# A change to a kernel

A Trainium2 kernel in Tile. Each change is traced through the code before it is run; then its result is given, and at the end why.

## The inputs

From the reference program:

~~~python
D_MODEL = 1024
BATCH = 1
SEQ = 512
DEPTH = 2
N_MIXERS = 2
N_HEADS = 16
HEAD_DIM = 64
ATTN_WIDTH = N_HEADS * HEAD_DIM
A_KV_HEADS = 2
A_WINDOW = 128
B_KV_HEADS = 2
CMP_BLOCK = 32
CMP_STRIDE = 16
CMP_HIDDEN = 256
SEL_BLOCK = 64
SEL_TOPK = 16
SEL_LOCAL = 2
B_WINDOW = 512
REL_BUCKETS = 32
REL_MAX_DIST = 1024
D_FF = -(-(8 * D_MODEL) // (3 * 256)) * 256
BLOCK_Q = 128
SEL_QCHUNK = 64
RMS_EPS = 1e-6
NEG_INF = -1e30
FORCE_SCORE = 1e6
N_A_LAYERS = (DEPTH + 1) // 2
N_B_LAYERS = DEPTH // 2
A_QKV_WIDTH = ATTN_WIDTH + 2 * A_KV_HEADS * HEAD_DIM
B_IN_WIDTH = ATTN_WIDTH + 6 * B_KV_HEADS * HEAD_DIM + 3 * N_HEADS
CHUNK = 64
LN_EPS = 1e-5
GMLP_HEADS = 4
GMLP_WIDTH = D_MODEL
GMLP_HEAD_DIM = GMLP_WIDTH // GMLP_HEADS
GMLP_BLOCK = 128
POOL_WINDOWS = (2, 4, 8, 16)
POOL_GROUPS = len(POOL_WINDOWS)
POOL_WIDTH = D_MODEL
POOL_GROUP_DIM = POOL_WIDTH // POOL_GROUPS
EVEN_IN = 3 * GMLP_WIDTH + 2 * POOL_WIDTH
EVEN_MIX = GMLP_WIDTH + POOL_WIDTH
MLA_HEADS = 16
def setup_inputs(seed=0):
    out = dict(first_inputs(seed))
    for name, value in second_inputs(seed + 1).items():
        if name != "x":
            out[name + "_2"] = value
    return out
def setup_inputs(seed=0):
    import zlib
    import numpy as np
    out = dict(_drawn_inputs(seed))
    spreads = {}
    factors = {'attn_norm': 4.768,
     'a_b_qkv': 5.39,
     'a_sinks': 8.0,
     'b_cmp_pos': 4.253,
     'ada_b_2': 8.0,
     'gmlp_norm_g_2': 8.0,
     'gmlp_norm_b_2': 8.0,
     'gmlp_bs_2': 8.0,
     'pool_b_2': 8.0,
     'pool_scale_2': 4.446,
     'mla_q_norm_g_2': 8.0,
     'mla_kv_norm_g_2': 8.0}
    for name, (base, spread) in spreads.items():
        noise = np.random.default_rng([zlib.crc32(name.encode()), seed]).standard_normal(out[name].shape)
        drawn = base * np.exp(spread * noise) if base else spread * noise
        out[name] = jnp.asarray(drawn.astype(out[name].dtype))
    for name, factor in factors.items():
        out[name] = (out[name] * factor).astype(out[name].dtype)
    return out
~~~

## The kernel

This version passes the check below. Parts that the changes do not touch are left out, as marked.

~~~python
import math
from itertools import chain
from contextlib import ExitStack
import numpy as np
import concourse.bass as bass
import concourse.tile as tile
from concourse import mybir
F32 = mybir.dt.float32
F32R = mybir.dt.float32r
I32 = mybir.dt.int32
AF = mybir.ActivationFunctionType
ALU = mybir.AluOpType
AX = mybir.AxisListType
PSUM = bass.MemoryType.PSUM
P = 128
S = 512
D = 1024
KD_ = D // P
H = 16
DH = 64
FF = 2816
NFF = FF // P
BIG = 1e30
RMS_EPS = 1e-6
LN_EPS = 1e-5
ALPHA = 4.0 ** 0.25
MLA_SCALE = 192 ** -0.5
def t5_bucket(n):
    n = np.maximum(n, 0)
    nf = np.maximum(n, 1).astype(np.float32)
    big = 16 + (np.log(nf / np.float32(16)) / np.float32(math.log(64)) * np.float32(16)).astype(np.int32)
    return np.where(n < 16, n, np.minimum(big, 31))
def shape_constants():
    def onehot(dist, valid):
        t = np.zeros((64, dist.size), np.float32)
        t[np.where(valid, t5_bucket(dist), 32), np.arange(dist.size)] = 1.0
        return t
# ... lines 38 to 40 left out
    return {"ident": np.eye(P, dtype=np.float32), "onehot": np.ascontiguousarray(oh),
            "sign": np.ascontiguousarray(np.repeat(np.array(
                [[-1, 1, -1, 1], [-1, 1, 1, -1]], np.float32).T, 32, axis=0)),
            "freq": np.ascontiguousarray(np.tile(
# ... lines 45 to 49 left out
class Net:
    def __init__(self, tc, I, out, dbg=None, stop=None):
        self.tc, self.nc, self.I, self.out = tc, tc.nc, I, out
        self.dbg = dbg or {}
        self.stop = stop
        self.n = 0
        self.flip = 0
        self.filler = None
        self.put_off = []
    def nm(self, s):
        self.n += 1
        return f"{s}_{self.n}"
    def keep(self, n):
        self.used += n
        return self.lasting[:, self.used - n:self.used]
    def mm(self):
        return self.psum.tile([P, S], F32, tag="mm", bufs=4, name=self.nm("mm"))
    def gg(self):
        return self.psum.tile([P, S], F32, tag="gg", bufs=2, name=self.nm("gg"))
    def tr(self):
        return self.psum.tile([P, S], F32, tag="tr", bufs=2, name=self.nm("tr"))
    def pv(self):
        return self.psum.tile([P, S], F32, tag="pv", bufs=1, name=self.nm("pv"))
    def pair(self, dt=F32R, shape=(P, 2, S)):
        return self.slots.tile(list(shape), dt, tag="pair", bufs=30, name=self.nm("pair"))
    def quarter(self, dt, shape=(P, 2, S)):
        return self.res.tile(list(shape), dt, tag="x", bufs=4, name=self.nm("x"))
    def residual(self):
        t = [self.quarter(F32) for _ in range(4)]
        return [t[j // 2][:, j % 2] for j in range(KD_)]
    def wk(self, dt=F32):
        return self.work.tile([P, S], dt, tag="wk", bufs=6, name=self.nm("wk"))
    def ow(self):
        return self.attn.tile([P, 2, P], F32, tag="ow", bufs=4, name=self.nm("ow"))
    def es(self):
        t = self.phase.tile([P, 10 * P], F32, tag="es", bufs=2, name=self.nm("es"))
        return t[:, 9 * P:], t[:, 7 * P:9 * P], t[:, 4 * P:7 * P], t[:, :4 * P]
    def pt2(self):
        return self.work.tile([P, 2, S], F32R, tag="pt", bufs=3, name=self.nm("pt"))
    def cw(self):
        return self.attn.tile([P, P], F32, tag="cw", bufs=6, name=self.nm("cw"))
    def pt(self):
        return self.work.tile([P, 2, S], F32R, tag="pt", bufs=3, name=self.nm("pt"))
    def col(self, n, dt=F32):
        return self.small.tile([P, n], dt, tag=f"col{n}", bufs=8, name=self.nm("col"))
    def raw(self):
        return self.wraw.tile([P, 1024], F32, tag="raw", bufs=3, name=self.nm("raw"))
    def split(self, raw, n, extra=False):
        nc = self.nc
        if extra:
            hi, lo = self.pair(F32R, (P, 1024)), self.pair(F32R, (P, 1024))
        else:
            hi = self.whi.tile([P, 1024], F32R, tag="hi", bufs=3, name=self.nm("hi"))
            lo = self.wlo.tile([P, 1024], F32R, tag="lo", bufs=3, name=self.nm("lo"))
        nc.scalar.copy(hi[:, :n], raw[:, :n])
        nc.vector.tensor_sub(lo[:, :n], raw[:, :n], hi[:, :n].bitcast(F32))
        return hi, lo
    def slab(self, w, row, nk, pieces, width=None, extra=False):
        nc = self.nc
        W = w.shape[-1]
# ... lines 110 to 134 left out
    def gemm(self, *args, **kw):
        for _ in self.gemm_steps(*args, **kw):
            pass
# ... lines 138 to 159 left out
    def later(self, keep=0):
        while len(self.put_off) > keep:
            self.put_off.pop(0)()
    def gemm_halves(self, w, row, x, groups, emit):
        nc = self.nc
        sl, ps = [], []
# ... lines 166 to 193 left out
                        sl.append(self.slab(w, row + k0 * P, kk, pieces))
                    hi, lo = sl[k0 // 4]
                    for k in range(kk):
                        xh, xl = x[k0 + k]
                        a, b = hi[:, k, m * P:(m + 1) * P], lo[:, k, m * P:(m + 1) * P]
                        first, last = k0 + k == 0, k0 + k == nk - 1
                        nc.tensor.matmul(ps, lhsT=a, rhs=xh, start=first, stop=False)
                        nc.tensor.matmul(ps, lhsT=a, rhs=xl, start=False, stop=False)
                        nc.tensor.matmul(ps, lhsT=b, rhs=xh, start=False, stop=last)
                    if k0 + kk == nk:
                        emit(2 * gi + m, ps)
                    yield
    def tok_part(self, ps, x, i, hi, lo, k0, kk, nk):
        nc = self.nc
        for k in range(kk):
            xh, xl = (t[:, i * P:(i + 1) * P] for t in x[k0 + k])
            first, last = k0 + k == 0, k0 + k == nk - 1
            nc.tensor.matmul(ps, lhsT=xh, rhs=hi[:, k], start=first, stop=False)
            nc.tensor.matmul(ps, lhsT=xh, rhs=lo[:, k], start=False, stop=False)
            nc.tensor.matmul(ps, lhsT=xl, rhs=hi[:, k], start=False, stop=last)
    def gemm_tok(self, w, row, col, x, ngroups, emit, stagger=1):
        nk = len(x)
        ns = -(-nk // 4)
        size = [min(4, nk - 4 * s) for s in range(ns)]
        banks = lambda g: (self.gg, self.tr, self.tr, self.mm) if g % 2 else (self.mm, self.mm, self.mm, self.pv)
        for g in range(ngroups - stagger):
            ps = [b()[:, :256] for b in banks(g)]
            for s in range(ns):
                hi, lo = self.slab(w, row + 4 * s * P, size[s], [(col + 256 * g, 256)])
                for i in range(4):
                    self.tok_part(ps[i], x, i, hi, lo, 4 * s, size[s], nk)
            for i in range(4):
                emit(g, i, ps[i])
        last = range(ngroups - stagger, ngroups)
        sl = {}
        for g in last:
            for s in range(ns):
                sl[g, s] = self.slab(w, row + 4 * s * P, size[s], [(col + 256 * g, 256)], extra=len(sl) >= 3)
        for i in range(4):
            for g in last:
                ps = banks(g)[i]()[:, :256]
                for s in range(ns):
                    self.tok_part(ps, x, i, *sl[g, s], 4 * s, size[s], nk)
                emit(g, i, ps)
            self.later(2)
    def tok_steps(self, w, row, col, x, ngroups, emit, bank):
        for g in range(ngroups):
            sl = [self.slab(w, row + 4 * s * P, 4, [(col + 256 * g, 256)]) for s in range(2)]
            for i in range(4):
                ps = bank()[:, :256]
                for s in range(2):
                    self.tok_part(ps, x, i, *sl[s], 4 * s, 4, 8)
                    if s:
                        emit(g, i, ps)
                    yield
    def rsqrt_cols(self, v, n, eps):
        nc = self.nc
        r, t = self.col(n), self.col(n)
        nc.scalar.activation(r, v, AF.Sqrt, bias=eps, scale=1.0)
        nc.vector.reciprocal(r, r)
        nc.vector.scalar_tensor_tensor(t, v, eps, r, op0=ALU.add, op1=ALU.mult)
        nc.vector.tensor_mul(t, t, r)
        nc.vector.tensor_scalar(t, t, -0.5, 1.5, op0=ALU.mult, op1=ALU.add)
        nc.vector.tensor_mul(r, r, t)
        return r
    def hilo(self, hi, lo, src, pool=False):
        self.nc.scalar.copy(hi, src)
        (self.nc.gpsimd if pool else self.nc.vector).tensor_sub(lo, src, hi.bitcast(F32))
    def square_sum(self, j, x):
        nc = self.nc
        if j == 0:
            self.acc = self.work.tile([P, S], F32, tag="acc", bufs=1, name=self.nm("acc"))
            nc.scalar.activation(self.acc, x, AF.Square)
        else:
            t = self.wk()
            nc.scalar.activation(t, x, AF.Square)
            nc.vector.tensor_add(self.acc, self.acc, t)
    def mean_square(self, ones):
        nc = self.nc
        ps = self.tr()
        for i in range(4):
            nc.tensor.matmul(ps[:, 2 * i:2 * i + 2], lhsT=self.acc[:, i * P:(i + 1) * P], rhs=ones,
                             start=True, stop=True)
        v = self.col(4)
        nc.vector.tensor_copy(v, ps[:, 0:8:2])
        return v
    def rms_scale(self, v, eps):
        nc = self.nc
        v = self.rsqrt_cols(v, 4, eps)
        ps = self.tr()
        for i in range(4):
            nc.tensor.transpose(ps[:, i * P:(i + 1) * P], v[:, i:i + 1].to_broadcast([P, P]), self.ident)
        r = self.work.tile([P, S], F32, tag="r", bufs=1, name=self.nm("r"))
        nc.scalar.copy(r, ps)
        return r
    def scaled(self, gcol):
        nc = self.nc
        res = []
        for j in range(0, KD_, 2):
            hi, lo = self.pair(), self.pair()
            for i in range(2):
                x = self.X[j + i]
                g = gcol(j + i)
                nc.scalar.activation(hi[:, i], x, AF.Copy, scale=g)
                nc.vector.scalar_tensor_tensor(lo[:, i], x, g, hi[:, i].bitcast(F32),
                                               op0=ALU.mult, op1=ALU.subtract)
                res.append((hi[:, i], lo[:, i]))
        return res
    def dump(self, name, tiles):
        if name in self.dbg:
            for j, t in enumerate(tiles):
                self.nc.sync.dma_start(self.dbg[name][j], t)
    def setup(self):
        nc, I = self.nc, self.I
        self.ident = self.keep(P)
        nc.sync.dma_start(self.ident, I["ident"])
        xq = [self.pair(F32, (P, 4, 256)) for _ in range(4)]
        a = I["x"]
        for c in range(4):
            nc.sync.dma_start(xq[c], bass.AP(tensor=a.tensor, offset=a.offset + 256 * c,
                                             ap=[[D, P], [P * D, 4], [1, 256]]))
        rows = self.wk()[:, :P]
        nc.gpsimd.memset(rows, 0.0)
        at = 0
        self.c1 = {}
        for name, n in (("attn_norm", 16), ("a_b_qkv", 10), ("a_b_o", 8), ("ffn_norm", 16),
                        ("final_norm", 8), ("c_2", 8), ("b_cmp_pos", 32)):
            a = I[name]
            nc.scalar.dma_start(rows[at:at + n], bass.AP(tensor=a.tensor, offset=a.offset,
                                                         ap=[[P, n], [1, P]]))
            self.c1[name] = at
            at += n
        a = I["a_sinks"]
        self.nsink = self.keep(H)
        nc.scalar.dma_start(self.nsink, bass.AP(tensor=a.tensor, offset=a.offset, ap=[[0, P], [1, H]]))
        rel = self.wk()[:64, :P]
        nc.gpsimd.memset(rel, 0.0)
        nc.scalar.dma_start(rel[:32, :H], I["rel_table"])
        nc.vector.tensor_scalar_mul(rel[:32, :H], rel[:32, :H], -1.0)
        nc.vector.memset(rel[32:33, :H], BIG)
        oh = self.pair(F32, (P, 1024))
        nc.scalar.dma_start(oh[:64], I["onehot"])
        self.valid = self.keep(1)
        nc.scalar.dma_start(self.valid, I["valid"])
        ps = self.tr()
        nc.tensor.transpose(ps[:, :P], rows, self.ident)
        self.cols1 = self.keep(P)
        nc.vector.tensor_copy(self.cols1, ps[:, :P])
        for j in range(KD_):
            ps = self.tr()
            for i in range(4):
                nc.tensor.transpose(ps[:, i * P:(i + 1) * P], xq[j // 2][:, i, j % 2 * P:j % 2 * P + P], self.ident)
            nc.vector.tensor_copy(self.X[j], ps)
        squares = self.col(16)
        for c in range(4):
            t = self.wk()
            for i in range(4):
                nc.scalar.activation(t[:, :256], xq[c][:, i], AF.Square,
                                     accum_out=squares[:, 4 * i + c:4 * i + c + 1])
        self.ms = self.col(4)
        nc.vector.tensor_reduce(out=self.ms, in_=squares.rearrange("p (i c) -> p i c", i=4), op=ALU.add, axis=AX.X)
        nc.vector.tensor_scalar_mul(self.ms, self.ms, 1.0 / D)
        self.ones_d = self.keep(2)
        nc.gpsimd.memset(self.ones_d, 1.0 / D)
        self.unit = self.keep(2)
        nc.gpsimd.memset(self.unit, 1.0)
        self.eps_rms = self.keep(1)
        nc.gpsimd.memset(self.eps_rms, RMS_EPS)
        self.one = self.keep(1)
        nc.gpsimd.memset(self.one, 1.0)
        self.nb8 = self.keep(8)
        b0 = self.c1["a_b_qkv"]
        nc.vector.tensor_scalar_mul(self.nb8, self.cols1[:, b0:b0 + 8], -0.125)
        nc.vector.tensor_scalar_mul(self.nsink, self.nsink, -1.0)
        lin = self.pair(F32, (P, 1024))
        for hf in range(2):
            ps = self.tr()
            nc.tensor.matmul(ps, lhsT=rel, rhs=oh[:64, hf * S:(hf + 1) * S], start=True, stop=True)
            nc.vector.tensor_copy(lin[:H, hf * S:(hf + 1) * S], ps[:H])
        self.lin = self.dram.tile([H, 1024], F32, name="lin_bias")
        nc.gpsimd.dma_start(self.lin, lin[:H])
        self.skew(0, 384)
    def skew(self, base, width):
        t = self.dram.tile([H, P, width], F32, name=f"skew{base}")
        self.skewed = t
        for h in range(0, H, 4):
            for i in range(4):
                self.nc.gpsimd.dma_start(t[h + i], bass.AP(tensor=self.lin.tensor,
                                                           offset=self.lin.offset + (h + i) * 1024 + base,
                                                           ap=[[0, P], [1, width]]))
    def more_constants(self):
        nc, I = self.nc, self.I
        self.eps_ln = self.keep(1)
        nc.gpsimd.memset(self.eps_ln, LN_EPS)
        self.ones = self.round_all[:, 1]
        nc.gpsimd.memset(self.ones.bitcast(F32), 1.0)
        rows = self.wk()[:, :P]
        nc.gpsimd.memset(rows, 0.0)
        at = 0
        for name, n in (("ada_b_2", 48), ("ln_g_2", 8), ("ln_b_2", 8), ("pool_b_2", 8), ("pool_scale_2", 8),
                        ("mla_q_norm_g_2", 2), ("mla_kv_norm_g_2", 1), ("gmlp_norm_g_2", 2),
                        ("gmlp_norm_b_2", 2)):
            a = I[name]
            nc.scalar.dma_start(rows[at:at + n], bass.AP(tensor=a.tensor, offset=a.offset,
                                                         ap=[[P, n], [1, P]]))
            self.c1[name] = at + P
            at += n
        ps = self.tr()
        nc.tensor.transpose(ps[:, :P], rows, self.ident)
        self.cols2 = self.keep(P)
        nc.vector.tensor_copy(self.cols2, ps[:, :P])
    def cols(self, name, n):
        o = self.c1[name]
        t = self.cols2 if o >= P else self.cols1
        return t[:, o % P:o % P + n]
    def col1(self, name, j):
        return self.cols(name, j + 1)[:, j:j + 1]
    def bias_tiles(self, g4, width):
        n = 1024 // width
        W = width + P
        res = []
        for h in range(4 * g4, 4 * g4 + 4, n):
            t = self.pair(F32, (P, n, width))
            for i in range(n):
                self.nc.gpsimd.dma_start(t[:, i], bass.AP(tensor=self.skewed.tensor,
                                                        offset=self.skewed.offset + (h + i) * P * W + P - 1,
                                                        ap=[[W - 1, P], [1, width]]))
            res.append(t)
        return res
    def fill(self, n=1):
        for _ in range(n):
            if self.filler is not None and next(self.filler, self) is self:
                self.filler = None
        self.put_off = []
    def pipeline(self, items, front, back, ahead, every=1, tail=1):
        q = []
        for n, it in enumerate(items):
            if n % every == 0:
                self.fill()
            q.append((front(*it), it))
            if len(q) > ahead:
                x, j = q.pop(0)
                back(x, *j)
        for x, j in q:
            self.fill(tail)
            back(x, *j)
        self.fill(99)
    def more(self, steps):
        first = self.filler
        self.filler = chain(first, steps) if first is not None else steps
    def q_pair(self, ps, r, bcol):
        nc = self.nc
        q = self.wk()
        nc.vector.scalar_tensor_tensor(q, ps, -0.125, r, op0=ALU.mult, op1=ALU.mult)
        t = self.pair()
        for i in range(2):
            a, b = i * DH, (1 - i) * DH
            src = q[a:a + DH]
            hi = t[a:a + DH, i]
            lo = t[b:b + DH, i]
            if bcol is None:
                nc.scalar.copy(hi, src)
                nc.vector.tensor_sub(lo, src, hi.bitcast(F32))
            else:
                bc = bcol[a:a + DH]
                nc.scalar.activation(hi, src, AF.Identity, bias=bc, scale=1.0)
                nc.vector.scalar_tensor_tensor(lo, src, bc, hi.bitcast(F32),
                                               op0=ALU.add, op1=ALU.subtract)
        return t
    def k_dup(self, k, dest):
        nc = self.nc
        for v in range(2):
            a, b = v * DH, (1 - v) * DH
            hi, lo = dest[v]
            src = k[a:a + DH]
            nc.scalar.copy(hi[a:a + DH], src)
            nc.scalar.copy(hi[b:b + DH], src)
            nc.vector.tensor_sub(lo[a:a + DH], src, hi[a:a + DH].bitcast(F32))
            nc.vector.tensor_sub(lo[b:b + DH], src, hi[a:a + DH].bitcast(F32))
        return dest
    def v_tok(self, v):
        nc = self.nc
        ps = self.tr()
        for i in range(4):
            nc.tensor.transpose(ps[:, i * P:(i + 1) * P], v[:, i * P:(i + 1) * P], self.ident)
        p3 = ps.rearrange("p (t v d) -> p t v d", t=4, v=2)
        t = self.pair(F32R, (P, 4, 2, P))
        for i in range(2):
            nc.scalar.copy(t[:, :, i, :DH], p3[:, :, i])
            nc.vector.tensor_sub(t[:, :, i, DH:], p3[:, :, i], t[:, :, i, :DH].bitcast(F32))
        return t
    def softmax_unit(self, q, kd, bias, boff, nkeys, k0, qb, init, ps_=None):
        nc = self.nc
        mn, sm = self.col(4), self.col(4)
        es = []
        w = max(nkeys, 256)
        for i in range(4):
            if i % (1024 // w if w != 384 else 2) == 0:
                buf = self.pair(F32, (P, 1024))
            ps = self.mm()
            lhs = q[i // 2][:, i % 2, qb * P:(qb + 1) * P]
            nc.tensor.matmul(ps[:, :nkeys], lhsT=lhs, rhs=kd[0][:, k0:k0 + nkeys], start=True, stop=False)
            nc.tensor.matmul(ps[:, :nkeys], lhsT=lhs, rhs=kd[1][:, k0:k0 + nkeys], start=False, stop=True)
            at = i % (1024 // w if w != 384 else 2) * w
            e = buf[:, at:at + w]
            nc.vector.tensor_tensor_reduce(out=e[:, :nkeys], in0=ps[:, :nkeys],
                                           in1=bias[i // (4 // len(bias))][:, i % (4 // len(bias)), boff:boff + nkeys],
                                           op0=ALU.add, op1=ALU.min, scale=1.0, scalar=init(i),
                                           accum_out=mn[:, i:i + 1])
            nc.scalar.activation(e[:, :nkeys], e[:, :nkeys], AF.Exp, bias=mn[:, i:i + 1], scale=-1.0,
                                 accum_out=sm[:, i:i + 1])
            es.append(e)
        return es, mn, sm
    def transposed(self, es, k0):
        nc = self.nc
        tr = self.tr()
        for i in range(4):
            nc.tensor.transpose(tr[:, i * P:(i + 1) * P], es[i][:, k0:k0 + P], self.ident)
        t = self.pt()
        self.hilo(t[:, 0], t[:, 1], tr)
        return t
    def heads_out(self, pv, oh, ol, qb):
        nc = self.nc
        o2, o = self.ow(), self.ow()
        p4 = pv.rearrange("p (h q) -> p h q", h=4)
        nc.scalar.copy(o2[:DH], p4[DH:, ::2])
        nc.scalar.copy(o2[DH:], p4[:DH, 1::2])
        nc.vector.tensor_add(o[:DH], p4[:DH, ::2], o2[:DH])
        nc.vector.tensor_add(o[DH:], p4[DH:, 1::2], o2[DH:])
        b = slice(qb * P, (qb + 1) * P)
        nc.scalar.copy(oh[:, :, b], o)
        nc.gpsimd.tensor_sub(ol[:, :, b], o, oh[:, :, b].bitcast(F32))
    def layer_a(self):
        nc, I = self.nc, self.I
        r = self.rms_scale(self.ms, self.eps_rms)
        xg = self.scaled(lambda j: self.col1("attn_norm", j))
        q = [None] * 8
        w = I["a_w_qkv"]
        w = bass.AP(tensor=w.tensor, offset=w.offset, ap=[[1280, 1024], [1, 1280]])
        kv = {}
        def emit(gi, ps):
            if gi == 0:
                for n, m in (("k", 0), ("v", 1)):
                    t, t2 = self.wk(), self.wk()
                    nc.vector.tensor_mul(t, ps[m], r)
                    nc.scalar.activation(t2, t, AF.Identity, bias=self.col1("a_b_qkv", 8 + m), scale=1.0)
                    if n == "k":
                        kp = [self.pair() for _ in range(2)]
                        kv[n] = self.k_dup(t2, [(p[:, 0], p[:, 1]) for p in kp])
                    else:
                        kv[n] = self.v_tok(t2)
                return
            for m in range(2):
                emit_q(m, ps[m])
        def emit_q(j, ps):
            q[j] = self.q_pair(ps, r, self.nb8[:, j:j + 1])
        groups = [[(1024, 256)]] + [[(256 * i, 256)] for i in range(4)]
        self.gemm(w, 0, xg, groups[:2], emit)
        self.filler = self.narrow_steps(w, 0, xg, groups[2:], lambda j, ps: emit_q(j + 2, ps), self.gg)
        kd, vs = kv["k"], kv["v"]
        o, state = [], {}
        def front(g4, qb):
            v = g4 // 2
            if qb == 0:
                state["bias"] = self.bias_tiles(g4, 256)
            k0 = max(qb - 1, 0) * P
            nk = min(qb + 1, 2) * P
            es, mn, sm = self.softmax_unit(q[2 * g4:2 * g4 + 2], kd[v], state["bias"], 256 - nk, nk, k0, qb,
                                           lambda i: self.nsink[:, 4 * g4 + i:4 * g4 + i + 1])
            d, den = self.col(4), self.col(4)
            nc.vector.tensor_sub(d, mn, self.nsink[:, 4 * g4:4 * g4 + 4])
            nc.scalar.activation(d, d, AF.Exp)
            nc.vector.tensor_add(den, sm, d)
            nc.vector.reciprocal(den, den)
            for i in range(4):
                nc.gpsimd.tensor_scalar(es[i][:, :nk], es[i][:, :nk], den[:, i:i + 1], self.one,
                                        op0=ALU.mult, op1=ALU.mult)
            return es
        def back(es, g4, qb):
            v = g4 // 2
            k0 = max(qb - 1, 0)
            n = min(qb + 1, 2)
            if qb == 0:
                state["o"] = (self.pair(), self.pair())
                o.extend((state["o"][0][:, i], state["o"][1][:, i]) for i in range(2))
            pv = self.pv()
            for kt in range(n):
                t = self.transposed(es, kt * P)
                for p in range(2):
                    nc.tensor.matmul(pv, lhsT=vs[:, k0 + kt, v], rhs=t[:, p],
                                     start=(kt == 0 and p == 0), stop=(kt == n - 1 and p == 1))
            self.heads_out(pv, *state["o"], qb)
            if (g4, qb) == (1, 3):
                self.more(self.narrow_steps(wo, 0, o[:4], [[(256 * i, 256)] for i in range(4)], emit_half, self.gg))
        def emit_half(j, ps):
            nc.vector.scalar_tensor_tensor(self.X[j], ps, self.col1("a_b_o", j), self.X[j],
                                           op0=ALU.add, op1=ALU.add)
        wo = I["a_w_o"]
        wo = bass.AP(tensor=wo.tensor, offset=wo.offset, ap=[[1024, 1024], [1, 1024]])
        self.pipeline([(g4, qb) for g4 in range(4) for qb in range(4)], front, back, 2, 1, 2)
        def emit_o(gi, ps):
            for m in range(2):
                j = 2 * gi + m
                nc.vector.tensor_add(self.X[j], ps[m], self.X[j])
                self.square_sum(j, self.X[j])
        self.gemm(wo, 512, o[4:], [[(256 * i, 256)] for i in range(4)], emit_o)
    def ada_start(self, layer):
        nc = self.nc
        if layer == 0:
            self.cond = self.keep(8)
            nc.scalar.activation(self.cond, self.cols("c_2", 8), AF.Silu)
            self.mod = [self.keep(24) for _ in range(2)]
            self.rows = self.dram.tile([6, D], F32, name="rows")
        self.ada = [self.pair(F32, (P, 1024)) for _ in range(3)]
        self.ada_todo = [(layer, k, c) for k in range(8) for c in range(3)]
    def ada_step(self, n=1):
        nc = self.nc
        a = self.I["ada_w_2"]
        for _ in range(n):
            if not self.ada_todo:
                return
            layer, k, c = self.ada_todo.pop(0)
            raw = self.work.tile([P, 1024], F32, tag="ada", bufs=1, name=self.nm("raw"))
            nc.sync.dma_start(raw, bass.AP(tensor=a.tensor, offset=a.offset + (layer * D + k * P) * 3 * D + c * D,
                                           ap=[[3 * D, P], [1, D]]))
            t = self.ada[c]
            if k == 0:
                nc.vector.tensor_scalar_mul(t, raw, self.cond[:, :1])
            else:
                nc.vector.scalar_tensor_tensor(t, raw, self.cond[:, k:k + 1], t, op0=ALU.mult, op1=ALU.add)
    def ada_finish(self, layer):
        nc = self.nc
        self.ada_step(24)
        ps = self.tr()
# ... lines 628 to 644 left out
        ps = self.tr()
        nc.tensor.transpose(ps[:n, :P], c[:, :n], self.ident)
        t = self.wk()
        nc.vector.tensor_copy(t[:n, :P], ps[:n, :P])
        nc.gpsimd.dma_start(self.rows[layer:layer + n // 8].rearrange("r (j p) -> (r j) p", p=P), t[:n, :P])
    def row(self, a, off, n=D):
        t = self.pair(F32, (P, 1024))
        self.nc.sync.dma_start(t[:, :n], bass.AP(tensor=a.tensor, offset=a.offset + off, ap=[[0, P], [1, n]]))
        return t
    def ffn(self, layer):
        nc, I = self.nc, self.I
        r = self.rms_scale(self.mean_square(self.ones_d), self.eps_rms)
        xg = self.scaled(lambda j: self.col1("ffn_norm", 8 * layer + j))
        wg = I["ffn_w_gu"]
        wg = bass.AP(tensor=wg.tensor, offset=wg.offset + layer * D * 2 * FF, ap=[[2 * FF, D], [1, 2 * FF]])
# ... lines 660 to 663 left out
        for half in range(2):
            hs = []
            cur = {}
            def emit(gi, ps):
                t1, t2 = self.wk(), self.wk()
                nc.vector.tensor_mul(t1, ps[0], r)
                nc.scalar.activation(t1, t1, AF.Silu)
                nc.vector.tensor_mul(t2, ps[1], r)
                nc.vector.tensor_mul(t2, t2, t1)
                t = self.pair()
                self.hilo(t[:, 0], t[:, 1], t2)
                hs.append((t[:, 0], t[:, 1]))
                self.ada_step(2 if gi == 0 else 1)
            self.gemm(wg, 0, xg, [[((half * nh + i) * P, P), (FF + (half * nh + i) * P, P)] for i in range(nh)],
                      emit)
            def emit_d(gi, ps):
                for m in range(2):
                    j = 2 * gi + m
                    nc.vector.tensor_add(self.X[j], ps[m], self.X[j])
                    if half:
                        self.square_sum(j, self.X[j])
                if half and gi == 0:
                    self.ada_finish(layer)
            self.gemm(wd, half * nh * P, hs, [[(256 * i, 256)] for i in range(4)], emit_d)
    def compress_in(self, i, src):
# ... lines 689 to 693 left out
        for par in range(2):
            for v in range(2):
                b = v * DH
                pos = (self.cols1 if par == v else self.posx)
                p0 = po if par == v else 16 * i
                for jh in range(2):
# ... lines 700 to 709 left out
    def compress(self, i, fs):
# ... lines 711 to 713 left out
        ps = self.pv()
# ... lines 715 to 724 left out
        tr = self.tr()
        for k in range(2):
            nc.tensor.transpose(tr[:, k * DH:(k + 1) * DH], u[:DH, k * P:(k + 1) * P], self.ident[:DH, :DH])
        hT = self.pt()
        self.hilo(hT[:, 0, :P], hT[:, 1, :P], tr[:, :P])
# ... lines 730 to 737 left out
        ps = self.pv()
# ... lines 739 to 746 left out
    def layer_b(self):
        nc, I = self.nc, self.I
        r = self.rms_scale(self.mean_square(self.ones_d), self.eps_rms)
        xg = self.scaled(lambda j: self.col1("attn_norm", 8 + j))
        kept = self.dram.tile([KD_, P, S], F32, name="residual")
        for j in range(KD_):
            nc.sync.dma_start(kept[j], self.X[j])
        w = I["b_w_in"]
        w = bass.AP(tensor=w.tensor, offset=w.offset, ap=[[1840, 1024], [1, 1840]])
        po = self.c1["b_cmp_pos"]
        self.posx = self.keep(32)
        nc.vector.tensor_copy(self.posx[:DH], self.cols1[DH:, po:po + 32])
        nc.vector.tensor_copy(self.posx[DH:], self.cols1[:DH, po:po + 32])
        gates = self.keep(192).rearrange("p (t c) -> p t c", t=4)
        kc = self.round_all[:, 2].rearrange("p (n v c) -> p n v c", n=2, v=2)
        cmp_in = self.attn.tile([P, S], F32, name="cmp_in")
# ... lines 763 to 767 left out
        def emit(gi, ps):
# ... lines 769 to 782 left out
            elif gi == 3:
# ... lines 784 to 786 left out
                for i in range(4):
                    nc.tensor.transpose(tr[:, i * P:(i + 1) * P], t[:, i * P:(i + 1) * P], self.ident)
                nc.scalar.activation(gates, tr.rearrange("p (t c) -> p t c", t=4)[:, :, :48], AF.Exp, scale=-1.0)
                g2 = gates.rearrange("p t c -> p (t c)")
# ... lines 791 to 798 left out
        def emit_q(j, ps):
            q[j] = self.q_pair(ps, r, None)
        def blocks(m):
# ... lines 802 to 808 left out
            else:
                tr = self.tr()
                for v in range(2):
                    d = self.wk()
                    d3 = d[:DH, :P].rearrange("p (n c) -> p n c", n=4)
                    nc.vector.tensor_copy(d3, u[:, None, v * 32:(v + 1) * 32].to_broadcast([DH, 4, 32]))
                    nc.tensor.transpose(tr[:, v * DH:(v + 1) * DH], d[:DH, :P], self.ident[:DH, :DH])
                t3 = tr[:, :P].rearrange("p (v d) -> p v d", v=2)
                for i in range(4):
# ... lines 818 to 821 left out
        groups += [[(256 * i, 256)] for i in range(4)]
        self.gemm(w, 0, xg, groups[:6], emit)
        self.filler = self.narrow_steps(w, 0, xg, groups[6:], lambda j, ps: emit_q(j + 4, ps), self.gg)
        o, state = [], {}
        gate = lambda g4, qb, br, i: gates[:, qb, 3 * (4 * g4 + i) + br:3 * (4 * g4 + i) + br + 1]
        def compressed(g4):
            v = g4 // 2
# ... lines 829 to 856 left out
        def front(g4, qb, br):
# ... lines 858 to 866 left out
            es, mn, sm = self.softmax_unit(q[2 * g4:2 * g4 + 2], kd[br][v], bias, S - nk, nk, 0, qb,
                                           lambda i: 3e38)
            den = self.col(4)
            nc.vector.reciprocal(den, sm)
# ... lines 871 to 874 left out
        def back(es, g4, qb, br):
            v = g4 // 2
            if br == 0:
                tr = self.tr()
                for i in range(4):
                    nc.tensor.transpose(tr[:, i * P:(i + 1) * P], es[:, i * P:(i + 1) * P], self.ident)
                t = state["cmp", g4] = self.pair()
                self.hilo(t[:, 0], t[:, 1], tr)
# ... lines 883 to 907 left out
        self.X = self.residual()
        for j in range(KD_):
            nc.sync.dma_start(self.X[j], kept[j])
        w = I["b_w_o"]
        w = bass.AP(tensor=w.tensor, offset=w.offset, ap=[[1024, 1024], [1, 1024]])
        def emit_o(gi, ps):
            for m in range(2):
                j = 2 * gi + m
                nc.vector.tensor_add(self.X[j], ps[m], self.X[j])
                self.square_sum(j, self.X[j])
        self.gemm(w, 0, o, [[(256 * i, 256)] for i in range(4)], emit_o)
    def final_norm(self):
# ... lines 920 to 924 left out
        h = []
        for j in range(KD_):
            if j % 2 == 0:
                hi, lo = self.pair(), self.pair()
# ... lines 929 to 933 left out
            h.append((a, b))
        for j in range(KD_):
            nc.vector.scalar_tensor_tensor(self.X[j], self.X[j], self.col1("final_norm", j), r,
                                           op0=ALU.mult, op1=ALU.mult)
            nc.gpsimd.dma_start(self.kept[j], self.X[j])
        return h
    def mean_scale(self, stats):
        mv = self.col(2)
        self.nc.vector.bn_aggr(mv, stats)
        return mv[:, :1], self.rsqrt_cols(mv[:, 1:2], 1, self.eps_ln)
    def gmlp_tables(self):
# ... lines 945 to 949 left out
        tr = self.tr()
        for h in range(4):
            nc.tensor.transpose(tr[:, h * P:(h + 1) * P], ws[:, h], self.ident)
        self.wT = self.pair()
        self.hilo(self.wT[:, 0], self.wT[:, 1], tr)
        bs = self.row(I["gmlp_bs_2"], 0, S)
        ps = self.tr()
        nc.tensor.matmul(ps, lhsT=self.ones, rhs=self.wT[:, 0], start=True, stop=False)
        nc.tensor.matmul(ps, lhsT=self.ones, rhs=self.wT[:, 1], start=False, stop=True)
        self.gT = self.pair(F32, (P, 8, P))
        for h in range(4):
            for d in range(2):
                nc.vector.scalar_tensor_tensor(self.gT[:, 2 * h + d], ps[:, h * P:(h + 1) * P],
                                               self.col1("gmlp_norm_b_2", d), bs[:, h * P:(h + 1) * P],
                                               op0=ALU.mult, op1=ALU.add)
    def pooled(self, g, xp):
# ... lines 966 to 979 left out
    def padded(self, eng, src):
        t = self.phase.tile([P, 16 + S], F32, tag="pad", bufs=3, name=self.nm("pad"))
        eng.tensor_scalar(t[:, :16], src, 0.0, 0.0, op0=ALU.min, op1=ALU.max)
        return t
    def layer_even(self):
        nc, I = self.nc, self.I
        self.gmlp_tables()
        self.edge = self.phase.tile([P, 4, 16], F32, name="edge")
        a = I["edge"]
        nc.scalar.dma_start(self.edge, bass.AP(tensor=a.tensor, offset=a.offset, ap=[[0, P], [16, 4], [1, 16]]))
        self.kept = self.dram.tile([KD_, P, S], F32, name="residual2")
# ... lines 991 to 1011 left out
        def spatial(j):
# ... lines 1013 to 1023 left out
            nc.vector.scalar_tensor_tensor(
                sv.rearrange("p (b t) -> p b t", b=4), ps.rearrange("p (b t) -> p b t", b=4),
                self.col1("gmlp_norm_g_2", d), self.gT[:, j, None, :].to_broadcast([P, 4, P]),
                op0=ALU.mult, op1=ALU.add)
            return sv
        svs = {}
        def emit_a(j, ps):
            if j % 2 == 0:
                svs[j], svs[j + 1] = spatial(j), spatial(j + 1)
            t1, t2 = self.wk(), self.wk()
            nc.scalar.activation(t1, ps[1], AF.Silu)
            nc.vector.tensor_mul(t2, ps[0], svs[j])
            nc.gpsimd.tensor_mul(t2, t2, t1)
            t = self.pair()
            self.hilo(t[:, 0], t[:, 1], t2)
            ab.append((t[:, 0], t[:, 1]))
# ... lines 1040 to 1044 left out
        def emit_b(j, ps):
# ... lines 1046 to 1055 left out
            def emit_p(_, ps2):
                for m in range(2):
                    jj = 2 * g + m
                    t = self.wk()
                    nc.scalar.activation(t, ps2[m], AF.Identity, scale=self.col1("pool_scale_2", jj),
                                         bias=pbs[:, jj:jj + 1])
                    nc.vector.tensor_mul(t, t, zs[jj])
                    u = self.pair()
                    self.hilo(u[:, 0], u[:, 1], t)
                    ab.append((u[:, 0], u[:, 1]))
            self.gemm(wpg, 0, pl[2 * g:2 * g + 2], [[(0, 256)]], emit_p)
        self.gemm(w, 0, h, [[(3 * D + j * P, P), (4 * D + j * P, P)] for j in range(8)], emit_b)
        self.X = self.residual()
        for j in range(KD_):
            nc.sync.dma_start(self.X[j], self.kept[j])
        xt = [self.pair(F32, (P, 1024)) for _ in range(4)]
        for i in range(4):
            for jh in range(2):
                tr = self.tr()
                for j in range(4):
                    nc.tensor.transpose(tr[:, j * P:(j + 1) * P], self.X[4 * jh + j][:, i * P:(i + 1) * P],
                                        self.ident)
                nc.scalar.activation(xt[i][:, jh * S:(jh + 1) * S], tr, AF.Copy, scale=ALPHA)
        gate = self.row(self.rows, 0)
        rows = [self.row(self.rows, (2 + n) * D) for n in range(2)]
        kept = self.dram.tile([4, P, D], F32, name="residual3")
        h = [(self.quarter(F32R), self.pair()) for _ in range(4)]
        wo = I["e_w_out_2"]
        wo = bass.AP(tensor=wo.tensor, offset=wo.offset, ap=[[D, 2 * D], [1, D]])
        stats = [self.small.tile([P, 4, 6], F32, tag="stats", bufs=8, name=self.nm("st")) for _ in range(4)]
        def emit_o(g, i, ps):
# ... lines 1087 to 1094 left out
            u = self.pair(F32, (P, 1024))
            nc.vector.scalar_tensor_tensor(u, xt[i], mean, rows[0], op0=ALU.subtract, op1=ALU.mult)
            nc.vector.scalar_tensor_tensor(u, u, rs, rows[1], op0=ALU.mult, op1=ALU.add)
            shift = self.col(1)
            nc.vector.scalar_tensor_tensor(shift, mean, -1.0, rs, op0=ALU.mult, op1=ALU.mult)
            nc.gpsimd.tensor_scalar(xt[i], xt[i], rs, shift, op0=ALU.mult, op1=ALU.add)
            def turn():
                for jh in range(2):
                    tr = self.tr()
                    for j in range(4):
                        nc.tensor.transpose(tr[:, j * P:(j + 1) * P],
                                            u[:, (4 * jh + j) * P:(4 * jh + j + 1) * P], self.ident)
                    t3 = tr.rearrange("p (j t) -> p j t", j=4)
                    for n in range(2):
                        hi, lo = (t[:, :, i * P:(i + 1) * P] for t in h[2 * jh + n])
                        self.hilo(hi, lo, t3[:, 2 * n:2 * n + 2])
            self.put_off.append(turn)
        self.gemm_tok(wo, 0, 0, ab, 4, emit_o)
        gain, bias = (self.row(self.rows, n * D) for n in (4, 5))
        for i in range(4):
            nc.gpsimd.tensor_mul(xt[i], xt[i], gain)
            nc.gpsimd.tensor_add(xt[i], xt[i], bias)
            nc.gpsimd.dma_start(kept[i], xt[i])
        return [(h[j // 2][0][:, j % 2], h[j // 2][1][:, j % 2]) for j in range(KD_)], kept
    def rope_tables(self):
        nc, I = self.nc, self.I
# ... lines 1121 to 1123 left out
        sgn = self.phase.tile([P, 2], F32, name="sgn")
        frq = self.phase.tile([P, 1], F32, name="frq")
# ... lines 1126 to 1151 left out
        self.tabq = self.phase.tile([P, 3, S], F32, name="tabq")
# ... lines 1153 to 1156 left out
    def layer_odd(self, h, kept):
        nc, I = self.nc, self.I
        w = I["o_w_in_2"]
        W = w.shape[-1]
# ... lines 1161 to 1169 left out
        def emit(gi, ps):
# ... lines 1171 to 1173 left out
            elif gi == 1:
                for k in range(2):
                    p = self.pair()
                    g = self.col1("mla_q_norm_g_2", k)
                    nc.scalar.activation(p[:, 0], ps[k], AF.Copy, scale=g)
                    nc.vector.scalar_tensor_tensor(p[:, 1], ps[k], g, p[:, 0].bitcast(F32),
# ... lines 1180 to 1185 left out
            else:
# ... lines 1187 to 1189 left out
                r = self.rms_scale(self.mean_square(ones_kv), self.eps_ln)
                nc.vector.scalar_tensor_tensor(kv, kv, self.col1("mla_kv_norm_g_2", 0), r,
                                               op0=ALU.mult, op1=ALU.mult)
                self.hilo(self.kvn[:, 0], self.kvn[:, 1], kv)
                tr = self.tr()
                for i in range(4):
                    nc.tensor.transpose(tr[:, i * P:(i + 1) * P], kv[:, i * P:(i + 1) * P], self.ident)
                self.hilo(self.kvt[:, 0], self.kvt[:, 1], tr)
                t1, t2 = self.wk(), self.wk()
# ... lines 1199 to 1205 left out
        def emit_z(hd, ps):
            if hd % 2 == 0:
                self.zp = self.pair(F32)
            t = self.zp[:, hd % 2]
            nc.scalar.activation(t, ps, AF.Silu)
            z.append(t)
        self.gemm_halves(w, 0, h, [[(256, 128), (384, 32), (416, 32), (416, 32), (384, 32)], [(0, 256)]], emit)
        self.gemm(w, 0, h, [[(448, 256)]], lambda gi, ps: emit(2, ps))
        self.filler = self.narrow_steps(w, 0, h, [[(448 + 256 * i, 256)] for i in range(1, 8)],
                                        lambda j, ps: emit_z(j + 2, ps), self.gg)
        self.mla_attention(qc, scq, z, kept)
    def mla_attention(self, qc, scq, z, kept):
# ... lines 1218 to 1227 left out
        stats = [self.small.tile([P, 4, 6], F32, tag="stats", bufs=8, name=self.nm("st")) for _ in range(4)]
        oz = []
        def qproj(hi, lo, c0):
            ps = self.mm()
            b = slice(c0, c0 + P)
            for k in range(2):
                xh, xl = qc[k]
                nc.tensor.matmul(ps, lhsT=hi[:, k, b], rhs=xh, start=(k == 0), stop=False)
                nc.tensor.matmul(ps, lhsT=hi[:, k, b], rhs=xl, start=False, stop=False)
                nc.tensor.matmul(ps, lhsT=lo[:, k, b], rhs=xh, start=False, stop=(k == 1))
            return ps
        def prod(ps, a, x):
            nc.tensor.matmul(ps, lhsT=a[0], rhs=x[0], start=True, stop=False)
            nc.tensor.matmul(ps, lhsT=a[0], rhs=x[1], start=False, stop=False)
            nc.tensor.matmul(ps, lhsT=a[1], rhs=x[0], start=False, stop=True)
        st = {}
        def project(h):
            if h % 2 == 0:
# ... lines 1246 to 1251 left out
                for i in range(2):
                    nc.tensor.transpose(tr[:, i * P:(i + 1) * P], raw[:, i * P:(i + 1) * P], self.ident)
                u = self.pair()
                self.hilo(u[:, 0, :256], u[:, 1, :256], tr[:, :256])
# ... lines 1256 to 1309 left out
        def back(es, h):
            pv = self.pv()
            for kt in range(4):
# ... lines 1313 to 1315 left out
                for qb in range(kt, 4):
                    nc.tensor.transpose(tr[:, (qb - kt) * P:(qb - kt + 1) * P], es[qb][:, kb], self.ident)
                t = self.pt2()
                self.hilo(t[:, 0, :n], t[:, 1, :n], tr[:, :n])
# ... lines 1320 to 1340 left out
            if h == 7:
                self.fill(99)
                for i in range(4):
                    xt.append(self.pair(F32, (P, 1024)))
                    nc.sync.dma_start(xt[i], kept[i])
                st["gate"] = self.row(self.rows, D)
                self.filler = self.tok_steps(wo, 0, 0, oz[:8], 4, emit_out(0), self.gg)
        def emit_out(half):
            return lambda g, i, ps: self.odd_out(g, i, ps, half, st["gate"], xt, stats, st.get("rows"))
        self.fill()
        project(0)
# ... lines 1352 to 1355 left out
        self.fill(99)
        st["rows"] = self.row(I["ln_g_2"], D), self.row(I["ln_b_2"], D)
        self.gemm_tok(wo, D, 0, oz[8:], 4, emit_out(1), stagger=2)
    def odd_out(self, g, i, ps, half, gate, xt, stats, rows):
        nc = self.nc
        b = slice(256 * g, 256 * g + 256)
# ... lines 1362 to 1364 left out
        if half:
            g_row, b_row = rows
            nc.vector.bn_stats(stats[i][:, g], xt[i][:, b])
            if g == 3:
# ... lines 1369 to 1375 left out
    def build(self):
        with ExitStack() as ctx:
            tc = self.tc
            pool = lambda name, bufs, **kw: ctx.enter_context(tc.tile_pool(name=name, bufs=bufs, **kw))
            const = pool("const", 1)
            self.lasting, self.used = const.tile([P, 1088 + 320], F32, name="lasting"), 0
            self.round_all = const.tile([P, 9, P], F32R, name="ones_all")
# ... lines 1383 to 1391 left out
            with tc.tile_pool(name="attn", bufs=1) as self.attn:
# ... lines 1393 to 1402 left out
            with tc.tile_pool(name="nsa", bufs=1) as self.attn:
# ... lines 1404 to 1409 left out
            with tc.tile_pool(name="second", bufs=1) as self.phase:
                h, kept = self.layer_even()
                self.layer_odd(h, kept)
_INS = ["x", "rel_table", "attn_norm", "ffn_norm", "final_norm", "a_w_qkv", "a_b_qkv", "a_sinks", "a_w_o",
# ... lines 1414 to 1418 left out
def kernel(**inputs):
# ... lines 1420 to 1425 left out
    for name, a in named.items():
        arrays[f"in_{name}_dram"] = a
        aps[name] = nc.dram_tensor(f"in_{name}_dram", a.shape, mybir.dt.from_np(a.dtype),
                                   kind="ExternalInput").ap()
    out = nc.dram_tensor("out_0_dram", (1, S, D), F32, kind="ExternalOutput").ap()
# ... lines 1431 to 1435 left out
~~~

## The check

Each version is built for the chip and then run in the instruction-level simulator with its race detector on. The run must end, and the outputs must be finite and agree with the reference within bounds. A version can fail by a data race, a semaphore race, a deadlock, NaN or inf, wrong values, a read of memory that it has not written, or a refusal by the build. The simulator fills memory that was never written with NaN and refuses most reads of bytes that still belong to an earlier tile. Tile gives a tile its slot at its first write; tiles of one tag take their slots in the order in which the code first writes them, while other ready work may be reordered; a deadlock over slots is found when the kernel is built. The race detector takes semaphore waits and drains, with what follows from them, as order. Queue order serves between TensorE's matmuls and transposes, except in the row-tile case below; on another engine it does not order a compute instruction's write after an earlier compute instruction's read, whatever the distance. It also counts as data races, when nothing orders them, two engines on one PSUM bank and 32-partition quadrant, reads included; two matmuls from different row tiles of one tiling mode into one bank and quadrant; and two Pool instructions in which different Q7 cores both read or both write the same 16 partitions, the cores being counted from each operand's start partition. A wait on an engine's compute instruction covers its earlier compute instructions. Most reads of SBUF or PSUM bytes last written under another tensor's name are refused, padding included.

## Change 1, to the kernel above

~~~diff
--- before.py
+++ after.py
@@ -286,10 +286,10 @@
         r = self.work.tile([P, S], F32, tag="r", bufs=1, name=self.nm("r"))
         nc.scalar.copy(r, ps)
         return r
-    def scaled(self, gcol):
+    def scaled(self, gcol, tiles=range(KD_)):
         nc = self.nc
         res = []
-        for j in range(0, KD_, 2):
+        for j in tiles[::2]:
             hi, lo = self.pair(), self.pair()
             for i in range(2):
                 x = self.X[j + i]
@@ -335,15 +335,19 @@
         nc.scalar.dma_start(oh[:64], I["onehot"])
         self.valid = self.keep(1)
         nc.scalar.dma_start(self.valid, I["valid"])
-        ps = self.tr()
-        nc.tensor.transpose(ps[:, :P], rows, self.ident)
         self.cols1 = self.keep(P)
-        nc.vector.tensor_copy(self.cols1, ps[:, :P])
+        self.xg = []
         for j in range(KD_):
+            if j == 2:
+                ps = self.tr()
+                nc.tensor.transpose(ps[:, :P], rows, self.ident)
+                nc.vector.tensor_copy(self.cols1, ps[:, :P])
             ps = self.tr()
             for i in range(4):
                 nc.tensor.transpose(ps[:, i * P:(i + 1) * P], xq[j // 2][:, i, j % 2 * P:j % 2 * P + P], self.ident)
             nc.vector.tensor_copy(self.X[j], ps)
+            if j % 2:
+                self.xg += self.scaled(lambda j: self.col1("attn_norm", j), range(j - 1, j + 1))
         squares = self.col(16)
         for c in range(4):
             t = self.wk()
@@ -526,7 +530,7 @@
     def layer_a(self):
         nc, I = self.nc, self.I
         r = self.rms_scale(self.ms, self.eps_rms)
-        xg = self.scaled(lambda j: self.col1("attn_norm", j))
+        xg = self.xg
         q = [None] * 8
         w = I["a_w_qkv"]
         w = bass.AP(tensor=w.tensor, offset=w.offset, ap=[[1280, 1024], [1, 1280]])
~~~

### Trace

1. Hunks in order.
 - Hunk 1: `scaled` gains `tiles=range(KD_)` and loops over `tiles[::2]`. It draws two `pair` tiles (`F32R`, (P, 2, S)) per step and reads `self.X` and a column from `gcol`.
 - Hunk 2: in `setup`, the transpose of `rows` and the copy into `self.cols1` move inside the `for j in range(KD_)` loop, under `if j == 2`. `self.xg` is created, and `self.scaled(...)` is called after each odd `j`. It touches tag `tr` (bufs 2), tag `pair` (bufs 30), `self.lasting` and `self.X`.
 - Hunk 3: `layer_a` takes `xg = self.xg` instead of calling `scaled`.

2. Loop arithmetic of `scaled`. With the default, `range(8)[::2]` gives 0, 2, 4, 6, the same as `range(0, KD_, 2)`, so `ffn` and `layer_b` (`self.scaled(lambda j: ...)`) are unaltered. From `setup`, `range(j - 1, j + 1)` with j=1 is range(0, 2), whose `[::2]` is just 0; with j=3 it is 2; with j=7 it is 6. Inside, `j + i` covers 0,1, then 2,3, 4,5 and 6,7. `res` receives two entries per call, so `self.xg` ends with eight (hi, lo) pairs in order 0 to 7. The lambda has its own parameter `j`, so the loop variable is not captured. Shapes and order agree with what `layer_a` used before.

3. Names at the call. `self.col1("attn_norm", j)` goes to `self.cols`, which reads `o = self.c1[name]`. The row loop earlier in `setup` sets `self.c1["attn_norm"] = 0` before the loop over `j`. `t = self.cols2 if o >= P else self.cols1` with o=0 takes `self.cols1`, and `self.cols2`, which does not exist yet, is not evaluated. `self.cols1 = self.keep(P)` still stands above the loop. So no Python error arises: the view exists. Whether its bytes have been written is a separate question, for step 5.

4. Where the view lies. `self.keep` hands out consecutive columns of `self.lasting`: `self.ident` takes 0 to 127, `self.nsink` 128 to 143, `self.valid` 144, `self.cols1` 145 to 272. The order of `keep` calls is unaltered. Before the loop the printed writes to `lasting` are the DMA into `self.ident`, the DMA into `self.nsink` and the DMA into `self.valid`. None reaches columns 145 to 272. Left-out lines of `build` stand between the creation of `lasting` and the rest, but those printed show `lasting` with `self.used` at 0 and no fill.

5. Is `cols1` written before its first read? Run the loop by hand.
 - j=0: `if j == 2` is false. `ps = self.tr()`, four transposes from `xq[0]`, then `nc.vector.tensor_copy(self.X[0], ps)`. `j % 2` is 0, so no call.
 - j=1: `if j == 2` is false again. Four transposes, copy into `self.X[1]`. `j % 2` is 1, so `self.scaled(..., range(0, 2))` is issued. It traces `nc.scalar.activation(hi[:, 0], x, AF.Copy, scale=g)` with g = `self.cols1[:, 0:1]`, column 145 of `lasting`. Then comes the `scalar_tensor_tensor` with the same g, and both again with column 146.
 - j=2: only now are `nc.tensor.transpose(ps[:, :P], rows, self.ident)` and `nc.vector.tensor_copy(self.cols1, ps[:, :P])` issued.
 So the four reads for tiles 0 and 1 stand in the code before the sole write of those columns.

6. Can scheduling bring the write forward? Dependencies are drawn from the order in which accesses are traced. A read traced before any write of the bytes has no producer to wait for, and the later `tensor_copy` into `self.cols1` overlaps the bytes read, so it becomes a write after a read and must wait for the ScalarE and VectorE reads. The reordering of ready work cannot cross that edge; it fixes the wrong order on every schedule. It also means that the accesses are ordered by a semaphore, so this is no data race.

7. What the read meets. `lasting` has its slot already from its first writes, so there is no slot question. Columns 145 and 146 hold the simulator's fill for memory never written, NaN. The `[P, 1]` scale operand of the ACTIVATE is read from those bytes: per the Trainium skill on ScalarE, the scale is a per-partition pointer operand applied as `fma(x, scale, bias)`, so it is a true memory read. The finding is a read of unwritten memory at the first `scaled` call, with NaN in `hi[:, 0]` as its consequence if it went on.

8. Later trips. At j=3, `scaled` for 2 and 3 follows the copy at j=2, so its g columns 147 and 148 are written. At j=7 likewise for 6 and 7. Only tiles 0 and 1 are affected.

9. PSUM tag `tr`. The new order of `tr` tiles is X0, X1, rows, X2 to X7, against rows first before. Each is drained by one VectorE copy into SBUF before its slot is needed two tiles later, and no copy waits on a later `tr` tile. `scaled` holds no `tr` tile. No cycle arises, though the copy of `rows` now also waits for the reads of step 5, which need only `self.X[0]` and `self.X[1]`.

10. Tag `pair`. First writes by `setup` are four `xq`, one `oh`, eight from `scaled`, then `lin`: 14 of 30 slots. The eight `xg` tiles now live from `setup`, and formerly began in `layer_a`; `xq`, `oh` and `lin` are released after their printed readers. Slots do not run out at this point, and no shape grows.

11. Operand legality. `hi[:, i]` is written by ScalarE as `F32R`, `lo` by VectorE from SBUF inputs starting at partition 0, all as in the unaltered body of `scaled`. The two SBUF tensor inputs start in the same quadrant. `self.X` tiles 0 and 1 are written by the `tensor_copy` of j=0 and j=1 before being read.

12. Weighing. The sole fault is the read of `cols1` columns 0 and 1 before the copy at `j == 2`, certain on every schedule because Tile orders that write after the reads. NaN in `xg` would be its downstream effect, but the read itself comes first. The forecast is a failure on a read of never-written memory in `setup`, at the first `scaled` activation.

Verdict before the run: it reads memory that it has not written, or goes out of bounds (chance of passing: 3 in 100).

### Result

The version read memory that it had not written, or went out of bounds.

~~~text
RuntimeError: Attempt to read data for sbuf tensor lasting_58 (id: 6) accessed memory that's uninitialized
~~~

## Trying a fix

Step 5 of the trace found this fault: the uninitialized read of `lasting_58` is the scale column of `self.cols1`, taken by `scaled` at j=1 before the copy at j=2. A repair has to place that copy ahead of the first `scaled` call; testing `j == 1` does so and keeps the interleaving.

~~~diff
--- before.py
+++ after.py
@@ -339,5 +339,5 @@
         self.xg = []
         for j in range(KD_):
-            if j == 2:
+            if j == 1:
                 ps = self.tr()
                 nc.tensor.transpose(ps[:, :P], rows, self.ident)
~~~

With the copy traced at j=1, every column that `scaled` reads in `setup` is written first, and `self.X[0]` still goes ahead of it. The `tr` tiles keep one short-lived reader each. Fourteen `pair` tiles are drawn by the end of `setup`, under 30, though the eight for `xg` now precede `lin`. Left-out lines of `build` could touch `self.X` or the norm between `setup` and `layer_a`, a small risk. Chance of passing: 93 in 100.

The patched version passed the check.

The run confirms that testing `j == 1` puts the copy into `self.cols1` ahead of its first reader, and that the remaining order fits the slots; the patched version was not run on a chip. It cures the fault without undoing the change. It gives up one step of the delay: only the tile-0 transposes now precede the transpose of `rows`. Putting the three lines back above the loop would also mend it, untried.

## Why change 1 failed

Rule, from the language's dependency tracking: a read traced before the first write of its bytes has no producer to wait for, and the later write is ordered behind it.

Before the change, `scaled` ran in `layer_a`, after all of `setup`, so the copy was traced first.

A chip would be harmed: the Trainium skill's ScalarE page gives ACTIVATE as `func(scale * in + bias)`, so leftover SBUF bytes would scale tiles 0 and 1 of `self.X` on their way into `xg` (not run).

The trace in hindsight. Step 5 decided it, by running j=0, 1 and 2 by hand. Step 6 rightly closed off rescue by reordering, and step 8 rightly limited the fault to tiles 0 and 1. The column sums hold: 128 + 16 + 1 = 145, and 145 + 128 ends before 273. The slot count 4 + 1 + 8 + 1 = 14 also holds. Step 4 noted left-out lines of `build`; the message settles that they do not fill the bytes read. The patched version shows that calling `scaled` inside `setup` fits the `tr` and `pair` slots of steps 9 and 10, with the copy one trip earlier.

To carry over. When a consumer is moved into a loop whose body also produces one of its operands under a condition, run the first trips by hand and check that the write comes before the first read, in an earlier trip or earlier in the same one. Tile keeps the traced order of a read and a later write of the same bytes and will not move the write ahead.
